# A change to a kernel

A Trainium2 kernel in raw Bass. Each change is traced through the code before it is run; then its result is given, and at the end why.

## The inputs

From the reference program:

~~~python
D_MODEL = 1024
BATCH = 1
SEQ = 1024
DEPTH = 1
CHUNK = 64
N_META = 16
HEAD_DIM = 64
SB_HEADS = 8
SWA_HEADS = 8
SWA_KV_HEADS = 2
SWA_GROUP = SWA_HEADS // SWA_KV_HEADS
SB_WIDTH = SB_HEADS * HEAD_DIM
SWA_WIDTH = SWA_HEADS * HEAD_DIM
SWA_KV_WIDTH = SWA_KV_HEADS * HEAD_DIM
MIX_WIDTH = SB_WIDTH + SWA_WIDTH
IN_WIDTH = 3 * SB_WIDTH + SWA_WIDTH + 2 * SWA_KV_WIDTH
IN_SPLITS = (SB_WIDTH, 2 * SB_WIDTH, 3 * SB_WIDTH, 3 * SB_WIDTH + SWA_WIDTH,
             3 * SB_WIDTH + SWA_WIDTH + SWA_KV_WIDTH)
SB_BLOCK = 128
WINDOW = 128
WINDOW_CHUNKS = WINDOW // CHUNK
ROPE_THETA = 10000.0
PEER_HEADS = 8
PEER_N_KEYS = 128
PEER_N_EXPERTS = PEER_N_KEYS * PEER_N_KEYS
PEER_KEY_DIM = 128
PEER_HALF = PEER_KEY_DIM // 2
PEER_TOPK = 16
PEER_TOKEN_BLOCK = 128
RMS_EPS = 1e-6
kernel_name = 'hybrid_stickbreak_swa_sink_peer_block'
_drawn_inputs = setup_inputs
def setup_inputs(seed: int = 0) -> dict:
    key = jax.random.key(seed)
    ks = jax.random.split(key, 16)
    f32 = jnp.float32
    nrm = lambda k, shape, s: jax.random.normal(k, shape, f32) * s
    return {
        'x': nrm(ks[0], (BATCH, SEQ, D_MODEL), 1.0),
        'meta_tokens': nrm(ks[1], (N_META, D_MODEL), 1.0),
        'ln_mix': 1.0 + nrm(ks[2], (DEPTH, D_MODEL), 0.02),
        'w_in': nrm(ks[3], (DEPTH, D_MODEL, IN_WIDTH), D_MODEL ** -0.5),
        'sb_out_norm': 1.0 + nrm(ks[4], (DEPTH, SB_WIDTH), 0.02),
        'swa_out_norm': 1.0 + nrm(ks[5], (DEPTH, SWA_WIDTH), 0.02),
        'sinks': nrm(ks[6], (DEPTH, SWA_HEADS), 0.5),
        'w_out': nrm(ks[7], (DEPTH, MIX_WIDTH, D_MODEL), MIX_WIDTH ** -0.5),
        'ln_ffn': 1.0 + nrm(ks[8], (DEPTH, D_MODEL), 0.02),
        'peer_query': nrm(ks[9], (DEPTH, D_MODEL, PEER_HEADS * PEER_KEY_DIM), D_MODEL ** -0.5),
        'peer_sub_keys': nrm(ks[10], (DEPTH, PEER_HEADS, 2, PEER_N_KEYS, PEER_HALF), PEER_HALF ** -0.5),
        'expert_u': nrm(ks[11], (DEPTH, PEER_N_EXPERTS, D_MODEL), D_MODEL ** -0.5),
        'expert_v': nrm(ks[12], (DEPTH, PEER_N_EXPERTS, D_MODEL), 0.1),
        'final_norm': 1.0 + nrm(ks[13], (D_MODEL,), 0.02),
    }
def setup_inputs(seed=0):
    import zlib
    import numpy as np
    out = dict(_drawn_inputs(seed))
    spreads = {}
    factors = {'sb_out_norm': 17.387,
     'swa_out_norm': 16.875,
     'sinks': 8.0,
     'ln_ffn': 30.244,
     'final_norm': 7.559}
    for name, (base, spread) in spreads.items():
        noise = np.random.default_rng([zlib.crc32(name.encode()), seed]).standard_normal(out[name].shape)
        drawn = base * np.exp(spread * noise) if base else spread * noise
        out[name] = __import__('jax').numpy.asarray(drawn.astype(out[name].dtype))
    for name, factor in factors.items():
        out[name] = (out[name] * factor).astype(out[name].dtype)
    return out
~~~

## The kernel

This version passes the check below. Parts that the changes do not touch are left out, as marked.

~~~python
from contextlib import ExitStack
import numpy as np
import concourse.bass as bass
from concourse import mybir
F32 = mybir.dt.float32
U32 = mybir.dt.uint32
ALU = mybir.AluOpType
ACT = mybir.ActivationFunctionType
AX = mybir.AxisListType
P = 128
D = 1024
SEQ = 1024
# ... lines 13 to 15 left out
PAIRS = HEADS // 2
DC = D // P
# ... lines 18 to 44 left out
GW = 2 * P
# ... lines 46 to 56 left out
LOGS, SOFT, LATER = 2, 4, 4
WEIGHTS = {f: LOGS + (step if each > 1 else 2 * step) for f, (step, each) in LATE_STEP.items()}
Z_BANKS = (2, 4, 5, 3)
ZB = len(Z_BANKS)
LKB = 6
def since(start, each, b, first):
    start += sum(each(LATE_OF[i]) for i in range(first))
    return each(first) * b + (start - each(first) * first)
def unit_base(b, first):
    return since(len(FIRST_UNITS), lambda f: len(LATE[f][1]), b, first)
def add_base(b, first):
    return since(sum(j < NT for _, j in FIRST_UNITS), lambda f: sum(j < NT for _, j in LATE[f][1]), b, first)
def out_base(b, first):
    return since(0, lambda f: LATE[f][1][-1][0] + 1, b, first)
def loads_of(f, m, units=None):
    return sum(1 + (j == NT) for _, j in LATE[f][1][m:units:LKB])
def late_units(first, group):
    return [u for u, at in enumerate(LATE_AT[first]) if at == group]
def last_of(first, i):
    return max(u for u, unit in enumerate(LATE[first][1]) if unit[0] == i)
SPANS = ((0, 512), (512, 512), (SEQ, META))
KEY_PARTS = (((0, 2), (2, 6)), ((1, 3), (3, 7)))
AHEAD = 2
QA, KA, QB = range(3)
CHUNKS = ([(QB, p, 0, 1) for p in range(PAIRS)] + [(m, p, 0, 1) for p in range(PAIRS) for m in (QA, KA)]
# ... lines 82 to 103 stand in the diff
C_ID, C_TRI, C_ONES, C_M01, C_MNEG, C_PERM = (P * i for i in range(6))
C_IOTA = 6 * P
C_WM = C_IOTA + NC
C_GAIN = C_WM + 2 * WIN
C_LNM = C_GAIN + 8
C_ID64 = C_LNM + DC
C_ALL = C_ID64 + HALF
class Own:
    def __init__(self, engine, semaphore):
        self.engine, self.semaphore, self.n = engine, semaphore, 0
    def link(self, instruction):
        self.n += 1
        instruction.then_inc(self.semaphore, 1)
        self.engine.wait_ge(self.semaphore, self.n)
    def settle(self):
        if self.n:
            self.engine.wait_ge(self.semaphore, self.n)
            self.engine.sem_clear(self.semaphore)
            self.n = 0
def block_program(nc, x, meta, w_chunks, w_v, w_kb, consts, rope_cs, w_out, sinks, ln_ffn, fnorm,
                  w_query, keys_t, experts, out):
    with ExitStack() as ctx:
        def sb(name, words):
            return ctx.enter_context(nc.sbuf_tensor(name, [P, words], F32))
        def sem(name):
            return ctx.enter_context(nc.semaphore(name))
# ... lines 130 to 137 left out
        def grid(view, a):
            return view.rearrange("p (a n) -> p a n", a=a)
        ps = ctx.enter_context(nc.psum_tensor("ps", [P, 8, 512], F32))
# ... lines 141 to 150 left out
        lnmix = cst[:, C_LNM:C_LNM + DC]
        ident64 = cst[:, C_ID64:C_ID64 + HALF]
        lnb = sb("lnb", D)
        fnb = sb("fnb", D)
        keysT = grid(sb("keysT", PH * NKEYS), PH)
        r_uv = sb("r_uv", NB * 2 * D)
        uv = grid(r_uv[:, :], NB)
        xnT_v, vall_v, xt_v = parts(r_uv, [DC * SEQ, (NT + 1) * VW, 2 * D])
        xnT = xnT_v.rearrange("p (b c n) -> p b c n", b=SEQ // GW, c=DC)
        vall, xt = grid(vall_v, NT + 1), grid(xt_v, 2)
        cs_at = DC * SEQ + (NT + 1) * VW
        xnM = grid(r_uv[:, cs_at + 2 * L:cs_at + 2 * L + DC * META], DC)
        cos, sin = parts(r_uv[:, cs_at:cs_at + 2 * L], [L, L])
        faz_v, fw_v = parts(vall_v[:, 2 * VW:NT * VW], [2 * GW * 2, 2 * GW * 2])
        ropt = r_uv[:, 6 * 2 * D:6 * 2 * D + GW]
        faz, fw = grid(faz_v, 2), grid(fw_v, 2)
        r_wo = sb("r_wo", DC * D)
        wout = grid(r_wo[:, :], DC)
        wkb_v, xTc_v = parts(r_wo, [DC * P, 2 * D])
        wkb = grid(wkb_v, DC)
        xTc = xTc_v.rearrange("p (u c n) -> p u c n", u=2, c=DC)
        r_wq = sb("r_wq", DC * D)
        wq = grid(r_wq[:, :], DC)
        wv = grid(r_wq[:, 0:DC * VW], DC)
        hnrep_v = sb("hnrep", GRP * D)
        hnrep = grid(hnrep_v[:, :], GRP)
        h2cur = sb("h2cur", D)
        wchunk = [grid(view, DC) for view in (hnrep[:, 0, :], hnrep[:, 1, :], h2cur[:, :])]
# ... lines 179 to 182 left out
        gid = [grid(view, GRP) for view in (gid_v[:, 0:P], gid_v[:, P:2 * P], perm)]
        r_wk = sb("r_wk", 12320)
        (pT_v, ssb_v, sq_v, qT_v, hs, hnn, in_v, topv_v, topf_v, cs_v, ci_v,
         lw1_v, tops_v, posf_v, idxf, idx1, g1, actv, gn, idx0, g0) = parts(r_wk, [
             2048, 2048, D, D, D, D, 512 + P + 512, 256, 256, PH * NC, PH * NC,
             512, K, K, K, K, K, K, K, K, K])
        TOP_AT = 2 * 2048 + 4 * D + 512 + P + 512
        pT = pT_v.rearrange("p (a h n) -> p a h n", a=2, h=8)
        s_all = grid(pT_v, 2 * PH)
        ssb = grid(ssb_v[:, 0:HEADS * WIN], HEADS)
        sq = grid(sq_v, 8)
        hnT = grid(sq_v, DC)
        half = TOPK // 2 * NC
        eq_pT, eq_ssb = (
            grid(view[:, 0:2 * step], 2)[:, :, 0:half].rearrange("p u (k n) -> p u k n", n=NC)
            for view, step in ((pT_v, PH * NKEYS), (ssb_v, half)))
        qT = grid(qT_v, PH)
        ob = grid(qT_v[:, 0:512], 4)
        qb_v, vown, oa_v = parts(in_v, [512, P, 512])
        qb = grid(qb_v, 4)
        oa = grid(oa_v, 4)
        topv, topf = grid(topv_v, 16), grid(topf_v, 16)
        topi = grid(topf_v.bitcast(U32), 16)
        cs, ci = grid(cs_v, PH), grid(ci_v, PH)
        tops, posf = grid(tops_v, PH), grid(posf_v, PH)
        pos = grid(posf_v.bitcast(U32), PH)
        gates, gn3 = (g0, g1), grid(gn, PH)
        idxf3 = grid(idxf, PH)
        idx = (idx0.bitcast(U32), idx1.bitcast(U32))
        lq_v, *lkv = parts(in_v, [512] + [2 * P] * 2)
        lq = grid(lq_v, 2)
        lkv += parts(sq_v, [2 * P] * (LKB - 2))
        lsp_v, lacc_v, lo_v = parts(ssb_v, [2 * 512, 512, 512])
        lsp, lacc, lo = lsp_v.rearrange("p (u h n) -> p u h n", u=2, h=2), grid(lacc_v, 2), grid(lo_v, 2)
        lsp2_v, lw0_v = parts(qT_v, [512, 512])
        lsp3 = (lsp[:, 0, :, :], lsp[:, 1, :, :], grid(lsp2_v, 2))
        lw = (grid(lw0_v, 2), grid(lw1_v, 2))
        kbx, kbt = pT_v[:, 0:L], ssb_v[:, 0:L]
        facc = ssb_v[:, 2 * 512:4 * 512].rearrange("p (u h n) -> p u h n", u=2, h=2)
        fo = grid(qT_v[:, 512:1024], PAIRS)
        q_first, (k_first_v,) = grid(hnn, PAIRS), parts(r_wk[:, TOP_AT:], [PAIRS * (GW + META)])
# ... lines 224 to 229 stand in the diff
            return i % 2 if i < NH else 6 + i % 2
        nssq, nr = small[:, 0:2], small[:, 2:4]
        mx, nmx, se, rs, rden = (small[:, 4 + 8 * i:12 + 8 * i] for i in range(5))
        r2 = small[:, 44:46]
        r3 = small[:, 46:48]
        r4 = small[:, 48:50]
        gsum = mx
        sinkb = small[:, 50:58]
        onecol = small[:, 58:59]
        epscol = small[:, 59:60]
        newton = small[:, 60:64]
        qb_dram = scratch("qb_dram", [P, PAIRS, SEQ])
        kb_dram = scratch("kb_dram", [P, KCOLS])
        vb_dram = scratch("vb_dram", [CHUNK + SEQ, P])
        oa_dram = scratch("oa_dram", [P, PAIRS, SEQ])
        lq_dram = scratch("lq_dram", [P, PAIRS, SEQ])
        lkv_dram = scratch("lkv_dram", [P, PAIRS, NT, 2 * P])
        lkm_dram = scratch("lkm_dram", [P, PAIRS, META])
        lvm_dram = scratch("lvm_dram", [META, PAIRS, P])
        consts_in, side_in, wv_in, wkb_in = sem("consts_in"), sem("side_in"), sem("wv_in"), sem("wkb_in")
        cs_in, fnb_in = sem("cs_in"), sem("fnb_in")
        x_in = [sem("x_in0"), sem("x_in1")]
        squared, scaled, turned, xT_ready = sem("squared"), sem("scaled"), sem("turned"), sem("xT_ready")
        xT_kept, v_summed, v_kept = sem("xT_kept"), sem("v_summed"), sem("v_kept")
        zeroed, k_summed, k_kept, k_turned, k_roped = (
            sem("zeroed"), sem("k_summed"), sem("k_kept"), sem("k_turned"), sem("k_roped"))
# ... lines 256 to 261 stand in the diff
        oa_first, fo_out = sem("oa_first"), sem("fo_out")
        eps_set = sem("eps_set")
        lq_in, lkv_in = [sem(f"lq_in{i}") for i in range(2)], [sem(f"lkv_in{i}") for i in range(LKB)]
        lz_half, lz_ready, llog_ready, lsp_ready, ltri_done, lacc_ready, lw_ready, lw_used = (
            sem("lz_half"), sem("lz_ready"), sem("llog_ready"), sem("lsp_ready"), sem("ltri_done"),
            sem("lacc_ready"), sem("lw_ready"), sem("lw_used"))
        lo_ready, lo_out = sem("lo_ready"), [sem(f"lo_out{i}") for i in range(2)]
        wout_in, wq_in = sem("wout_in"), sem("wq_in")
        wout_scaled = sem("wout_scaled")
        tile_in, score_done, max_ready, exp_ready, p_ready = (
            sem("tile_in"), sem("score_done"), sem("max_ready"), sem("exp_ready"), sem("p_ready"))
        pt_done, pt_kept_a, pt_kept_v, ob_done, ob_ready, ssq_done, r2_ready = (
            sem("pt_done"), sem("pt_kept_a"), sem("pt_kept_v"), sem("ob_done"), sem("ob_ready"),
            sem("ssq_done"), sem("r2_ready"))
        mix_done, h2_ready, h2_squared, hn_ready = (
            sem("mix_done"), sem("h2_ready"), sem("h2_squared"), sem("hn_ready"))
        hnT_done, hnT_kept, qT_done, qT_kept, key_done, key_kept = (
            sem("hnT_done"), sem("hnT_kept"), sem("qT_done"), sem("qT_kept"), sem("key_done"),
            sem("key_kept"))
        oa_in, gate_in, gate_exp, routed = sem("oa_in"), sem("gate_in"), sem("gate_exp"), sem("routed")
        rows_in = [sem(f"rows_in{i}") for i in range(NB)]
        idx_ready, dotted, diag_ready, rows_used = (
            sem("idx_ready"), sem("dotted"), sem("diag_ready"), sem("rows_used"))
        hs_in = sem("hs_in")
        gate_in2, gate_exp2, routed2, idx_ready2 = (
            sem("gate_in2"), sem("gate_exp2"), sem("routed2"), sem("idx_ready2"))
        gid_ready = sem("gid_ready")
        h2_copied, h2_free, h3_ready, h3_squared, out_ready, out_done = (
            sem("h2_copied"), sem("h2_free"), sem("h3_ready"), sem("h3_squared"), sem("out_ready"),
            sem("out_done"))
        passed = {}
        for name in ("pe", "act", "dve", "pool", "sp"):
            passed[name] = sem("passed_" + name)
        act_own, dve_own = sem("act_own"), sem("dve_own")
        def gate(eng, name, semaphore, value):
            eng.wait_ge(semaphore, value)
            eng.sem_inc(passed[name], 1)
# ... lines 299 to 301 left out
        def _(sp_eng):
# ... lines 303 to 314 left out
            e.dma_start(sinkb[:, :], sinks.partition_broadcast(P)).then_inc(side_in, 16)
            e.dma_start(lnb[:, :], ln_ffn.partition_broadcast(P)).then_inc(side_in, 16)
# ... lines 317 to 322 left out
            def load_chunk(c):
                m, p, t0, t1 = CHUNKS[c]
                e.dma_start(chunk_home(c), w_chunks[m, p]).then_inc(
                    chunk_in[c % WB] if c < TAIL else tail_in[c - TAIL], 16)
# ... lines 327 to 339 left out
            def store_piece(i):
                m, p, tb, c = PIECES[i]
                t0 = GW * tb
                if m == QB:
                    s = STAGED.index(i)
                    e.wait_ge(q_roped, TURNED.index(i) + 1)
                    e.dma_start(qb_dram[:, p, t0:t0 + GW], stage[s % STB]).then_inc(stage_out[s % STB], 16)
                elif tb:
                    s = STAGED.index(i)
                    e.wait_ge(proj_kept, i + 1)
                    if m == QA:
                        e.dma_start(lq_dram[:, p, t0:t0 + GW], stage[s % STB]).then_inc(stage_out[s % STB], 16)
                    else:
                        e.dma_start(lkv_dram[:, p, 2 * tb:2 * tb + 2, 0:P], grid(stage[s % STB], 2)
                                    ).then_inc(stage_out[s % STB], 16)
                elif m == KA:
                    e.wait_ge(proj_kept, i + 1)
                    e.dma_start(lkv_dram[:, p, 0:2, 0:P], grid(k_first[:, p, 0:GW], 2)).then_inc(kf_out, 16)
                    e.dma_start(lkm_dram[:, p, :], k_first[:, p, GW:GW + META]).then_inc(kf_out, 16)
# ... lines 359 to 368 left out
            for s in range(NS + 2):
                if s - 1 in PIECE_AT:
                    i = PIECE_AT[s - 1]
                    m, p, tb, c = PIECES[i]
                    if CHUNK_END[c] == i and c + WB < TAIL:
                        e.wait_ge(proj_summed, i + 1)
                        load_chunk(c + WB)
                    if m != QB:
                        store_piece(i)
                if s - 2 in PIECE_AT and PIECES[PIECE_AT[s - 2]][0] == QB:
                    store_piece(PIECE_AT[s - 2])
                if s == 7:
                    e.wait_ge(side_out, 16 * 6)
                    for m in range(STB):
                        e.wait_ge(stage_out[m], 16)
                    load_window(0)
                    load_rows(0)
                if s == 34:
                    e.wait_ge(lw_used, len(FIRST_UNITS))
                    e.wait_ge(lacc_ready, sum(j < NT for _, j in FIRST_UNITS))
                    e.wait_ge(qT_done, PH)
                    for c in range(TAIL, TAIL + 3):
                        load_chunk(c)
                if s == 2:
                    e.wait_ge(k_summed, 3)
                    e.wait_ge(xT_kept, NT + 1 + AHEAD)
                if 2 <= s < 2 + DC:
                    e.dma_start(wout[:, s - 2, :], w_out[:, s - 2, :]).then_inc(wout_in, 16)
                if 2 + DC <= s < 2 + 2 * DC:
                    e.dma_start(wq[:, s - 2 - DC, :], w_query[:, s - 2 - DC, :]).then_inc(wq_in, 16)
                for p in range(PAIRS):
                    if s == (18, 18, 21, 21)[p]:
                        e.wait_ge(oa_first, p + 1)
                        e.dma_start(oa_dram[:, p, P:GW], fo[:, p, :]).then_inc(fo_out, 16)
            for m in range(STB):
                e.wait_ge(stage_out[m], 16 * sum(i < NH for i in STAGED[m::STB]))
            e.wait_ge(kf_out, 16 * 2 * PAIRS)
            e.wait_ge(v_out, 16 * 2 * PAIRS)
            e.wait_ge(fo_out, 16 * PAIRS)
            e.sem_inc(h2_free, 1)
# ... lines 409 to 419 stand in the diff
                pairs = units[-1][0] + 1
                def pair_of(i):
                    return bass.ds(2 * (b - first) + i, 1) if first else slice(i, i + 1)
                def load_queries(i):
                    e.dma_start(lq[:, i % 2:i % 2 + 1, :], lq_dram[:, pair_of(i), GW * g:GW * g + GW]
                                ).then_inc(lq_in[i % 2], 16)
                def store_out(i):
                    gate(e, "sp", lo_ready, ob_ + i + 1)
                    e.dma_start(oa_dram[:, pair_of(i), GW * g:GW * g + GW], lo[:, i % 2:i % 2 + 1, :]
                                ).then_inc(lo_out[i % 2], 16)
                gate(e, "sp", mix_done, 4 * b + 8)
                load_queries(0)
                load_queries(1)
# ... lines 433 to 438 stand in the diff
                    if j < NT:
                        e.dma_start(grid(lkv[m], 1), lkv_dram[:, pair_of(i), j:j + 1, :].rearrange("p o j c -> p (o j) c")
                                    ).then_inc(lkv_in[m], 16)
                    else:
                        e.dma_start(grid(lkv[m][:, 0:META], 1), lkm_dram[:, pair_of(i), :]).then_inc(lkv_in[m], 16)
                        e.dma_start(grid(lkv[m][0:META, P:2 * P], 1), lvm_dram[:, pair_of(i), :]
                                    ).then_inc(lkv_in[m], 16)
                    for p in range(pairs):
                        if u == last_of(first, p) + LKB:
                            if p + 2 < pairs:
                                load_queries(p + 2)
                            store_out(p)
                gate(e, "sp", lw_used, ub + len(units))
                load_window(b + 2)
                for p in range(pairs):
                    if last_of(first, p) + LKB >= len(units):
                        store_out(p)
                gate(e, "sp", lo_out[0], 8 * (ob_ + pairs))
                gate(e, "sp", lo_out[1], 8 * (ob_ + pairs))
                load_first_half(b + 2)
            def store_block(b):
                e.wait_ge(out_ready, b + 1)
                e.dma_start(out[P * b:P * b + P, :], h2cur[:, :]).then_inc(out_done, 16)
            for b in range(NT):
                if b:
                    store_block(b - 1)
                    e.wait_ge(out_done, 16 * b)
                    e.sem_inc(h2_free, 1)
# ... lines 467 to 472 stand in the diff
                    gate(e, "sp", mix_done, 4 * b + 8)
                    load_window(b + 2)
                    load_first_half(b + 2)
            store_block(NT - 1)
            e.wait_ge(out_done, 16 * NT)
        @block.gpsimd
        def _(pool):
            g = nc.gpsimd
            pool.sem_inc(xT_kept, AHEAD)
            g.memset(g1, 0.0).then_inc(zeroed, 1)
            def keep_xT(n, u, rows, into):
                gate(pool, "pool", xT_ready, n + 1 + AHEAD)
                g.tensor_copy(into, xTc[:, u, :, 0:rows]).then_inc(xT_kept, 1)
            with g.Fori(0, NT // 2) as m:
                for u in range(2):
                    keep_xT(2 * m + u, u, P,
                            xnT[:, bass.ds(m, 1), :, P * u:P * u + P].rearrange("p o c n -> p (o c) n"))
            keep_xT(NT, 0, META, xnM[:, :, :])
            def add_to(acc, sp, c0, own):
                if own:
                    i = g.tensor_copy(acc[:, :, c0:c0 + P], sp[:, :, c0:c0 + P])
                if c0 + own < GW:
                    i = g.tensor_tensor(acc[:, :, c0 + own:GW], acc[:, :, c0 + own:GW], sp[:, :, c0 + own:GW], ALU.add)
                return i
            for u, (p, j) in enumerate(FIRST_UNITS):
# ... lines 498 to 511 left out
            opens = {1: (q_roped, len(TURNED)), 2: (proj_summed, NH), NARROW: (proj_summed, NP)}
            def gathers_of(b, late=None):
                for k in range(K):
# ... lines 515 to 522 left out
                    gate(pool, "pool", rows_used, G + (3 if 6 <= G < GRP * NARROW else 1))
# ... lines 524 to 532 left out
        def _(act):
# ... lines 534 to 546 left out
            def front(n, u, rows, m):
# ... lines 548 to 550 left out
                rsqrt_mean(nr[0:rows, u:u + 1], nssq[0:rows, u:u + 1], D).then_inc(squared, 1)
# ... lines 552 to 568 left out
            for i, (c0, w) in enumerate(SPANS):
# ... lines 570 to 573 left out
            def keep_piece(i):
                m, p, tb, c = PIECES[i]
                if tb == 0 and m != QB:
                    into = (q_first if m == QA else k_first)[:, p, :]
                else:
                    s = STAGED.index(i)
                    into = stage[s % STB]
                    if s >= STB:
                        gate(act, "act", stage_out[s % STB], 16 * (s // STB))
                w = GW + META if m == KA and tb == 0 else GW
                act.wait_ge(proj_summed, i + 1)
                a.activation(into, ps[:, piece_bank(i), 0:w], ACT.Copy, scale=1.0 if m == KA else QSCALE).then_inc(proj_kept, 1)
# ... lines 586 to 622 left out
            def tile_step(step, t):
# ... lines 624 to 629 left out
                elif step == "pT":
                    for i in range(2):
                        act.wait_ge(pt_done, 4 * t + i + 1)
# ... lines 633 to 635 left out
                elif step == "ob":
                    act.wait_ge(ob_done, t + 1)
                    a.activation(sq[:, 4:8, :], grid(ps[:, 6, :], 4), ACT.Square)
                    a.activation(ob[:, :, :], grid(ps[:, 6, :], 4), ACT.Copy)
                elif step == "oa":
# ... lines 641 to 645 left out
                elif step == "h2sq":
                    act.wait_ge(h2_ready, t + 1)
                    link(a.activation(hnn, hs[:, :], ACT.Square, accum_out=r3[:, 0:1]))
                    rsqrt_mean(r3[:, 1:2], r3[:, 0:1], D).then_inc(h2_squared, 1)
                elif step == "r2":
                    act.wait_ge(ssq_done, t + 1)
                    rsqrt_mean(r2, ps[:, 7, 0:2], HEADS * HD).then_inc(r2_ready, 1)
                elif step == "hnT":
# ... lines 654 to 657 left out
                elif step[0] == "qT":
# ... lines 659 to 661 left out
                elif step[0] == "keys":
                    for m, (i, bank) in enumerate(KEY_PARTS[step[1]]):
# ... lines 664 to 666 left out
                elif step == "gexp":
                    act.wait_ge(gate_in, t + 1)
                    a.activation(gn[:, 0:K // 2], gn[:, 0:K // 2], ACT.Exp).then_inc(gate_exp, 1)
                elif step == "gexp2":
# ... lines 671 to 673 left out
            for s in range(NS + 1):
                if s - 1 in PIECE_AT:
                    keep_piece(PIECE_AT[s - 1])
# ... lines 677 to 683 left out
                if s in at0:
                    tile_step(at0[s], 0)
                if s in (30, 31):
                    if s == 30:
                        gate(act, "act", fo_out, 16 * PAIRS)
                    for part in range(2):
                        tile_step(({30: "qT", 31: "keys"}[s], part), 0)
                if s == FIRST_AT:
                    act.wait_ge(wout_in, 16 * DC)
                if FIRST_AT <= s < FIRST_AT + DC:
                    last = a.activation(wout[:, s - FIRST_AT, :], wout[:, s - FIRST_AT, :], ACT.Copy,
                                        scale=mixgain[:, s - FIRST_AT:s - FIRST_AT + 1])
                    if s == FIRST_AT + DC - 1:
                        last.then_inc(wout_scaled, 1)
            at = {5: "exp", 8: "pT", 10: "ob", 11: "oa", 13: "r2", 16: "h2sq", 19: "hnT", 24: ("qT", 0),
                  26: ("keys", 0), 28: ("qT", 1), 30: ("keys", 1), 50: "gexp"}
            def finish(b):
                act.wait_ge(h3_ready, b + 2)
                link(a.activation(ssb_v[:, 0:D], h2cur[:, :], ACT.Square, accum_out=r4[:, 0:1]))
                rsqrt_mean(r4[:, 1:2], r4[:, 0:1], D).then_inc(h3_squared, 1)
            def experts_of(b, more, late=None):
                for n in range(NG):
                    act.wait_ge(dotted, K * b + GRP * (n + 1))
                    link(a.activation(actv[:, GRP * n:GRP * n + GRP], actv[:, GRP * n:GRP * n + GRP], ACT.Gelu))
                    act.wait_ge(gid_ready, NG * b + n + 1)
# ... lines 709 to 716 stand in the diff
                        tile_step(at[n], b + 1)
                    if n == 24:
                        tile_step("gexp2", b)
                    if late is not None and (late_units(late, n - WEIGHTS[late]) or late_units(late, n - LOGS)):
                        log_exp_table()
                        for u in late_units(late, n - WEIGHTS[late]):
                            late_weights(b, late, u)
                        for u in late_units(late, n - LOGS):
                            late_logs(b, late, u)
            own.settle()
            for b in range(NT):
                experts_of(b, b < NT - 1, LATE_OF[b] if b < len(LATE_OF) else None)
            finish(NT - 1)
        @block.vector
        def _(dve):
            v = nc.vector
            own = Own(dve, dve_own)
            link = own.link
            dve.sem_inc(xT_ready, AHEAD)
            dve.sem_inc(h3_ready, 1)
            v.memset(onecol, 1.0)
            v.memset(epscol, EPS).then_inc(eps_set, 1)
            dve.wait_ge(consts_in, 16)
            def polish(r, sums, n):
                rows, w = r.shape
# ... lines 742 to 747 left out
            def front(n, u, rows):
                dve.wait_ge(squared, n + 1)
                polish(nr[0:rows, u:u + 1], nssq[0:rows, u:u + 1], D)
                v.tensor_scalar(xt[0:rows, u, :], xt[0:rows, u, :], nr[0:rows, u:u + 1], None, ALU.mult
                                ).then_inc(scaled, 1)
            def back(n, u, rows):
# ... lines 754 to 756 left out
                for c in range(0, DC, 4):
# ... lines 758 to 779 left out
            for i, (c0, w) in enumerate(SPANS):
# ... lines 781 to 784 left out
            def rope_piece(i):
                m, p, tb, c = PIECES[i]
                n = TURNED.index(i)
# ... lines 788 to 790 left out
                link(rotate(stage[STAGED.index(i) % STB], ropt, ps[:, 6 + n % 2, 0:GW], slice(GW * tb, GW * tb + GW)))
                dve.sem_inc(q_roped, 1)
            def softplus(u, sp, az, z, c0, own_):
                i = v.scalar_tensor_tensor(out=sp[:, :, c0:GW], in0=z, scalar=0.0, in1=az, op0=ALU.max, op1=ALU.add)
                if own_:
                    link(i)
                    i = v.tensor_tensor(sp[:, :, c0:c0 + P], sp[:, :, c0:c0 + P],
# ... lines 798 to 809 left out
            def first_out(p):
                place, base = 7 - p // 2, GW * (p % 2)
                v.tensor_copy(oa[:, p, :], ps[:, place, base:base + P])
                v.tensor_copy(fo[:, p, :], ps[:, place, base + P:base + GW]).then_inc(oa_first, 1)
            def late_softplus(b, first, u):
                g, units = LATE[first]
                r, c0, own_ = extent(g, units[u][1])
                sp = lsp3[u % 3][0:r, :, :]
                dve.wait_ge(llog_ready, unit_base(b, first) + u + 1)
                softplus(u, sp, sp[:, :, c0:GW], bank(u, r, c0), c0, own_)
# ... lines 820 to 853 left out
            def tile_step(step, t):
# ... lines 855 to 870 left out
                elif step == "norm":
# ... lines 872 to 876 left out
                elif step == "pT":
                    for i in range(2):
                        dve.wait_ge(pt_done, 4 * t + i + 3)
                        last = v.tensor_copy(pT[:, 1, 4 * i:4 * i + 4, :], grid(ps[:, 4 + i, :], 4))
                    last.then_inc(pt_kept_v, 1)
                elif step == "r2":
                    dve.wait_ge(r2_ready, t + 1)
                    polish(r2, ps[:, 7, 0:2], HEADS * HD)
                elif step == "h2":
# ... lines 886 to 890 left out
                    v.scalar_tensor_tensor(out=hg, in0=ps[:, 4:6, :], scalar=r2[:, 1:2], in1=hg,
                                           op0=ALU.mult, op1=ALU.add).then_inc(h2_ready, 1)
                elif step == "hn":
                    dve.wait_ge(h2_squared, t + 1)
                    polish(r3[:, 1:2], r3[:, 0:1], D)
                    v.scalar_tensor_tensor(out=hnn, in0=hs, scalar=r3[:, 1:2], in1=lnb[:, :],
                                           op0=ALU.mult, op1=ALU.mult).then_inc(hn_ready, 1)
                elif step[0] == "cands":
                    tile_step(("scores", step[1]), t)
                    tile_step(("numbers", step[1]), t)
                elif step[0] in ("scores", "numbers"):
# ... lines 902 to 914 left out
                elif step[0] == "gate":
# ... lines 916 to 920 left out
                elif step[0] == "routed":
# ... lines 922 to 932 left out
                elif step[0] == "top":
# ... lines 934 to 936 left out
                elif step[0] == "pick":
# ... lines 938 to 958 left out
            for s in range(NS + 2):
                if s - 2 in PIECE_AT and PIECES[PIECE_AT[s - 2]][0] == QB:
                    rope_piece(PIECE_AT[s - 2])
# ... lines 962 to 973 left out
            dve.wait_ge(proj_summed, CHUNK_END[TAIL - 1] + 1)
# ... lines 975 to 978 left out
            def finish(b):
                dve.wait_ge(h3_squared, b + 1)
                polish(r4[:, 1:2], r4[:, 0:1], D)
                dve.wait_ge(fnb_in, 16)
                v.scalar_tensor_tensor(out=h2cur[:, :], in0=h2cur[:, :], scalar=r4[:, 1:2], in1=fnb[:, :],
# ... lines 984 to 995 left out
            def experts_of(b, more, late=None):
# ... lines 997 to 1001 left out
                for n in range(NG + 1):
                    if n < NG:
                        for k in range(GRP * n, GRP * n + GRP):
                            slot = SLOT[K * b + k]
                            dve.wait_ge(rows_in[slot], 16 * VISIT[K * b + k])
                            v.tensor_tensor_reduce(uv[:, slot, 0:D], uv[:, slot, 0:D], hnrep[:, k % GRP, :], 1.0, 0.0,
# ... lines 1008 to 1035 left out
        def _(pe):
# ... lines 1037 to 1040 left out
            def front(n, u, rows):
                pe.wait_ge(xT_ready, n + 1)
                pe.wait_ge(scaled, n + 1)
                for c in range(DC):
# ... lines 1045 to 1047 left out
            def back(n, u, rows):
                pe.wait_ge(v_kept, n + 1)
                pe.wait_ge(xT_ready, n + 1 + AHEAD)
                for bank, c0, w in ((4 + 2 * u, 0, 512), (5 + 2 * u, 512, P)):
                    for c in range(DC):
                        last = t_.matmul(ps[0:rows, bank, 0:w], xTc[:, u, c, 0:rows], wv[:, c, c0:c0 + w],
                                         start=c == 0, stop=c == DC - 1)
# ... lines 1055 to 1057 left out
            with t_.Fori(0, NT // 2 - 1) as m:
                front(2 * m + 1, 1, P)
                back(2 * m, 0, P)
                front(2 * m + 2, 0, P)
                back(2 * m + 1, 1, P)
            front(NT - 1, 1, P)
            back(NT - 2, 0, P)
            front(NT, 0, META)
            back(NT - 1, 1, P)
            back(NT, 0, META)
            pe.wait_ge(wkb_in, 16)
            pe.wait_ge(xT_kept, NT + 1 + AHEAD)
            for i, (c0, w) in enumerate(SPANS):
                for c in range(DC):
                    into = grid(ps[:, i, 0:w], 2) if w > META else ps[:, i, 0:w]
                    tokens = xnT[:, 2 * i:2 * i + 2, c, :] if w > META else xnM[:, c, :]
                    last = t_.matmul(into, wkb[:, c, :], tokens, start=c == 0, stop=c == DC - 1)
                last.then_inc(k_summed, 1)
            pe.wait_ge(v_kept, NT + 1 + AHEAD)
            for i, (c0, w) in enumerate(SPANS):
                pe.wait_ge(k_kept, i + 1)
                t_.matmul(ps[:, 3 + i, 0:w], perm, kbx[:, c0:c0 + w], start=True, stop=True).then_inc(k_turned, 1)
            def sum_piece(i):
                m, p, tb, c = PIECES[i]
                if CHUNK_START[c] == i and c < TAIL:
# ... lines 1083 to 1093 stand in the diff
                if m == KA and tb == 0:
                    for c in range(DC):
                        last = t_.matmul(ps[:, place, GW:GW + META], w[:, c, :], xnM[:, c, :], start=c == 0,
                                         stop=c == DC - 1)
                last.then_inc(proj_summed, 1)
            def turn_piece(i):
                n = TURNED.index(i)
                if n >= 2:
                    gate(pe, "pe", q_roped, n - 1)
                pe.wait_ge(proj_kept, i + 1)
                t_.matmul(ps[:, 6 + n % 2, 0:GW], perm, stage[STAGED.index(i) % STB], start=True, stop=True
                          ).then_inc(q_turned, 1)
            def bank(u, r, c0, c1=GW):
                return grid(ps[0:r, Z_BANKS[u % ZB], :], 2)[:, :, c0:c1]
            def unit_scores(u, h, r, c0, k, q):
                rows = slice(HD * h, HD * h + HD)
                t_.matmul(bank(u, r, c0)[:, h, :], k[rows, 0:r], q[rows, c0:GW], start=h == 0, stop=False,
                          skip_group_check=True).then_inc((lz_half, lz_ready)[h], 1)
            def unit_later(u, r, c0, own, sp, acc):
                rest = c0 + own
                last = t_.matmul(bank(u, r, c0), negtri[0:r, 0:r], sp[0:r, :, c0:GW], start=False,
                                 stop=not own and rest == GW, skip_group_check=True)
                if own:
                    last = t_.matmul(bank(u, r, c0, rest), ident, maskneg.unsqueeze(1).to_broadcast([P, 2, P]),
                                     start=False, stop=rest == GW, skip_group_check=True)
# ... lines 1119 to 1190 left out
            def tile_step(step, t):
# ... lines 1192 to 1201 left out
                elif step == "pT":
                    pe.wait_ge(p_ready, t + 1)
                    for own, w in ((0, PREV), (1, P)):
                        for i in range(2):
# ... lines 1206 to 1208 left out
                            last.then_inc(pt_done, 1)
                elif step == "pv":
# ... lines 1211 to 1218 left out
                    last.then_inc(ob_done, 1)
                elif step == "ssq":
# ... lines 1221 to 1225 left out
                elif step[0] == "mix":
# ... lines 1227 to 1235 left out
                elif step == "hnT":
                    pe.wait_ge(hn_ready, t + 1)
                    for c in range(DC):
# ... lines 1239 to 1242 left out
                elif step[0] == "query":
                    h = step[1]
                    if h == 0:
                        pe.wait_ge(wq_in, 16 * DC)
                        pe.wait_ge(hnT_kept, 2 * t + 2)
                    for c in range(DC):
                        last = t_.matmul(ps[:, 4 + h // 4, P * (h % 4):P * (h % 4) + P], wq[:, c, P * h:P * h + P],
                                         hnT[:, c, :], start=c == 0, stop=c == DC - 1)
                    last.then_inc(qT_done, 1)
                elif step[0] == "keys":
# ... lines 1253 to 1262 left out
            for s in range(NS + 1):
# ... lines 1264 to 1270 left out
                for h in range(2):
                    for u in (2 * c, 2 * c + 1):
                        if 0 <= u < len(FIRST_UNITS):
                            first_scores(u, h)
                for step in at0.get(s, ()):
                    tile_step(step, 0)
                if s in PIECE_AT:
                    sum_piece(PIECE_AT[s])
                if s - 1 in PIECE_AT and PIECES[PIECE_AT[s - 1]][0] == QB:
                    turn_piece(PIECE_AT[s - 1])
            at = {3: ["scores"], 7: ["pT"], 9: ["pv"], 10: [("mix", 0)], 11: [("mix", 1)], 12: ["ssq", ("mix", 2)],
                  13: [("mix", 3)], 18: ["hnT"], 29: [("keys", 1)]}
            at.update({20 + h: [("query", h)] for h in range(PH)})
            at[25].append(("keys", 0))
            def experts_of(b, more, late=None):
                for n in range(NG):
                    if late is not None:
                        for u in late_units(late, n):
                            late_scores(b, late, u, 0)
                    if n == 0:
                        pe.wait_ge(h3_ready, b + 1)
                    pe.wait_ge(diag_ready, K * b + GRP * n + GRP)
                    for i in range(2):
                        for j in range(GRP):
                            slot = SLOT[K * b + GRP * n + j]
                            last = t_.matmul(ps[HALF * j:HALF * j + HALF, i, :], uv[:, slot, 0:HALF],
# ... lines 1297 to 1304 stand in the diff
                    if late is not None:
                        for u in late_units(late, n - LATER):
                            late_later(b, late, u)
                        for u in late_units(late, n - WEIGHTS[late] - 1):
                            late_weigh(b, late, u)
                        for u in late_units(late, n):
                            late_scores(b, late, u, 1)
            for b in range(NT):
                experts_of(b, b < NT - 1, LATE_OF[b] if b < len(LATE_OF) else None)
def constants():
    f = np.float32
    s, t = np.arange(P)[:, None], np.arange(P)[None, :]
    c = np.zeros((P, C_ALL), f)
    c[:, C_ID:C_ID + P] = s == t
    c[:, C_TRI:C_TRI + P] = -(s >= t).astype(f)
    c[:, C_ONES:C_ONES + P] = -1
    c[:, C_M01:C_M01 + P] = s < t
    c[:, C_MNEG:C_MNEG + P] = np.where(s < t, 0, NEG)
    c[:, C_PERM:C_PERM + P] = s == (t // HD) * HD + (t + HD // 2) % HD
    c[:, C_IOTA:C_IOTA + NC] = np.arange(NC)
    c[:, C_ID64:C_ID64 + HALF] = s % HALF == np.arange(HALF)[None, :]
    part = np.concatenate([[0] * META, [1] * CHUNK, [2] * CHUNK, [3] * CHUNK])[None, :]
    chunk = s // CHUNK
    seen = (part == 0) | (part == 1 + chunk) | (part == 2 + chunk)
    c[:, C_WM:C_WM + WIN] = np.where(seen & (part != 1), 0, NEG)
# ... lines 1330 to 1339 left out
def kernel(x, meta_tokens, ln_mix, w_in, sb_out_norm, swa_out_norm, sinks, w_out, ln_ffn, peer_query,
# ... lines 1341 to 1350 left out
    w_chunks = np.stack([np.stack([rows(m[:, P * i:P * i + P]) for i in range(PAIRS)]) for m in (qa, ka, qb)])
# ... lines 1352 to 1355 left out
    consts[:, C_LNM:C_LNM + DC] = np.asarray(ln_mix)[0].reshape(DC, P).T
    keys_t = np.asarray(peer_sub_keys)[0].transpose(1, 3, 0, 2).reshape(P, PH, NKEYS)
    given = [
        ("x", np.asarray(x)[0]), ("meta", np.asarray(meta_tokens)), ("w_chunks", w_chunks),
        ("w_v", rows(np.concatenate([va, vb], axis=1))), ("w_kb", rows(kb)), ("consts", consts),
        ("rope_cs", rope_table()), ("w_out", rows(w_out)), ("sinks", np.asarray(sinks)[0]),
        ("ln_ffn", np.asarray(ln_ffn)[0]), ("fnorm", np.asarray(final_norm)),
# ... lines 1363 to 1370 left out
    out = nc.dram_tensor("result", (SEQ, D), F32, kind="ExternalOutput").ap()
    block_program(nc, *args, out)
    got = run_bass_kernel_spmd(nc, [arrays], core_ids=[0]).results[0]["result"]
    return got.reshape(1, SEQ, D)
~~~

## The check

Each version is built for the chip and then run in the instruction-level simulator with its race detector on. The run must end, and the outputs must be finite and agree with the reference within bounds. A version can fail by a data race, a semaphore race, a deadlock, NaN or inf, wrong values, a read of memory that it has not written, or a refusal by the build. The simulator fills memory that was never written with NaN and refuses most reads of bytes that still belong to an earlier tile. The race detector takes semaphore waits and drains, with what follows from them, as order. Queue order serves between TensorE's matmuls and transposes, except in the row-tile case below; on another engine it does not order a compute instruction's write after an earlier compute instruction's read, whatever the distance. It also counts as data races, when nothing orders them, two engines on one PSUM bank and 32-partition quadrant, reads included; two matmuls from different row tiles of one tiling mode into one bank and quadrant; and two Pool instructions in which different Q7 cores both read or both write the same 16 partitions, the cores being counted from each operand's start partition. A wait on an engine's compute instruction covers its earlier compute instructions. Most reads of SBUF or PSUM bytes last written under another tensor's name are refused, padding included.

## Change 1, to the kernel above

~~~diff
--- before.py
+++ after.py
@@ -82,22 +82,24 @@
           + [(QA, 0, 1, 4), (KA, 0, 1, 4), (QA, 1, 1, 4), (KA, 1, 1, 4), (QA, 2, 1, 4)]
           + [(QB, p, 1, 4) for p in range(PAIRS)] + [(KA, 2, 1, 4), (QA, 3, 1, 4), (KA, 3, 1, 4)])
 TAIL = len(CHUNKS) - 3
-PIECES = ([(m, p, tb, c) for c, (m, p, t0, t1) in enumerate(CHUNKS[:TAIL]) for tb in range(t0, t1)]
-          + [CHUNKS[c][:2] + (1, c) for c in range(TAIL, TAIL + 3)]
-          + [CHUNKS[c][:2] + (tb, c) for c in range(TAIL, TAIL + 3) for tb in (2, 3)])
+TWICE = (14, 15, 16)
+PIECES = ([(m, p, tb, c) for c, (m, p, t0, t1) in enumerate(CHUNKS[:TAIL]) for tb in range(t0, 2 if c in TWICE else t1)]
+          + [CHUNKS[c][:2] + (1, c) for c in range(TAIL, TAIL + 3)])
+NH = len(PIECES)
+PIECES += [CHUNKS[c][:2] + (tb, c) for c in (*range(TAIL, TAIL + 3), *TWICE) for tb in (2, 3)]
 NP = len(PIECES)
-NH = NP - 6
+BESIDE = {n: NH + i for i, n in enumerate((0, 1, 2, 3, 4, 5, 14, 16, 17, 18, 19, 20))}
 WB = 3
 STB = 4
 STAGED = [i for i, (m, p, tb, c) in enumerate(PIECES) if m == QB or tb]
 TURNED = [i for i, (m, p, tb, c) in enumerate(PIECES) if m == QB]
 K_PIECE = {p: i for i, (m, p, tb, c) in enumerate(PIECES) if m == KA and tb == 0}
-CHUNK_END = {c: i for i, (m, p, tb, c) in enumerate(PIECES)}
+CHUNK_END = {c: i for i, (m, p, tb, c) in enumerate(PIECES[:NH])}
 CHUNK_START = {c: i for i, (m, p, tb, c) in reversed(list(enumerate(PIECES)))}
-GAP = (26, 32)
-PIECE_AT = {i + (GAP[1] - GAP[0] if i >= GAP[0] else 0): i for i in range(NH)}
+BARE = (13, 16, 19, 24, *range(25, 32))
+PIECE_AT = dict(zip([s for s in range(NH + len(BARE)) if s not in BARE], range(NH)))
 NS = max(PIECE_AT) + 1
-NARROW = 9
+NARROW = 24
 SLOT = [2 * ((2, 3, 0)[m % 3] if m < NARROW else (1, 2, 3, 0)[(m - NARROW) % 4]) + j
         for m in range(NT * NG) for j in range(GRP)]
 VISIT = [SLOT[:G + 1].count(slot) for G, slot in enumerate(SLOT)]
@@ -224,6 +226,7 @@
         k_first = grid(k_first_v, PAIRS)
         stage = [view[:, GW * u:GW * u + GW] for view in (lw1_v, fnb) for u in range(2)]
         tail_chunk = [grid(view, DC) for view in (ssb_v[:, 0:D], ssb_v[:, D:2 * D], sq_v)]
+        twice_chunk = [grid(view, DC) for view in (ssb_v[:, D:2 * D], pT_v[:, 0:D], pT_v[:, D:2 * D])]
         def chunk_home(c):
             return wchunk[c % WB] if c < TAIL else tail_chunk[c - TAIL]
         def piece_bank(i):
@@ -256,6 +259,7 @@
         side_out, v_out, kf_out = sem("side_out"), sem("v_out"), sem("kf_out")
         chunk_in = [sem(f"chunk_in{i}") for i in range(WB)]
         tail_in = [sem(f"tail_in{i}") for i in range(3)]
+        twice_in = [sem(f"twice_in{i}") for i in range(3)]
         stage_out = [sem(f"stage_out{i}") for i in range(STB)]
         proj_summed, proj_kept, q_turned, q_roped = (
             sem("proj_summed"), sem("proj_kept"), sem("q_turned"), sem("q_roped"))
@@ -409,11 +413,18 @@
             gate(e, "sp", mix_done, 4)
             load_window(1)
             load_first_half(1)
-            for i in range(NH, NP):
+            for i in range(NH, NH + 6):
                 store_piece(i)
-            e.dma_start(fnb[:, :], fnorm.partition_broadcast(P)).then_inc(fnb_in, 16)
-            for m in range(STB):
-                e.wait_ge(stage_out[m], 16 * len(STAGED[m::STB]))
+            def load_twice():
+                for m, c in enumerate(TWICE):
+                    gate(e, "sp", *((pt_done, 8), (ob_done, 2), (ob_done, 2))[m])
+                    e.dma_start(twice_chunk[m], w_chunks[CHUNKS[c][:2]]).then_inc(twice_in[m], 16)
+            def store_rest():
+                for i in range(NH + 6, NP):
+                    store_piece(i)
+                for m in range(STB):
+                    e.wait_ge(stage_out[m], 16 * len(STAGED[m::STB]))
+                e.dma_start(fnb[:, :], fnorm.partition_broadcast(P)).then_inc(fnb_in, 16)
             def late_moves(b, first):
                 g, units = LATE[first]
                 ub, ob_ = unit_base(b, first), out_base(b, first)
@@ -433,6 +444,8 @@
                 for u, (i, j) in enumerate(units):
                     m = u % LKB
                     if u == 2:
+                        if b == 0:
+                            store_rest()
                         gate(e, "sp", qT_done, PH * b + 2 * PH)
                     if u >= LKB:
                         gate(e, "sp", lw_used, ub + u - LKB + 1)
@@ -467,6 +480,8 @@
                 if b < NT - 1:
                     e.wait_ge(h2_copied, b + 1)
                     load_rows(b + 1)
+                if b == 0:
+                    load_twice()
                 if b < len(LATE_OF):
                     late_moves(b, LATE_OF[b])
                 elif b + 2 < NT:
@@ -709,8 +724,8 @@
                     for k in range(GRP * n, GRP * n + GRP):
                         a.activation(uv[:, SLOT[K * b + k], 0:HALF], gid[(NG * b + n) % 3][:, k % GRP, :], ACT.Copy,
                                      scale=actv[:, k:k + 1]).then_inc(diag_ready, 1)
-                    if b == 0 and 1 <= n <= NP - NH:
-                        keep_piece(NH + n - 1)
+                    if b == 0 and n - 1 in BESIDE:
+                        keep_piece(BESIDE[n - 1])
                     if n == 1 and b:
                         finish(b - 1)
                     if more and n in at:
@@ -1083,11 +1098,15 @@
                     gate(pe, "pe", chunk_in[c % WB], 16 * (c // WB + 1))
                 elif CHUNK_START[c] == i:
                     gate(pe, "pe", tail_in[c - TAIL], 16)
+                elif c in TWICE and tb == 2:
+                    gate(pe, "pe", twice_in[TWICE.index(c)], 16)
                 if i >= 2:
                     gate(pe, "pe", proj_kept, i - 1)
                 if i == NH:
                     gate(pe, "pe", q_roped, len(TURNED))
-                w, place = chunk_home(c), piece_bank(i)
+                if i == NH + 7:
+                    gate(pe, "pe", h2_ready, 2)
+                w, place = twice_chunk[TWICE.index(c)] if i >= NH + 6 else chunk_home(c), piece_bank(i)
                 for c in range(DC):
                     last = t_.matmul(ps[:, place, 0:GW], w[:, c, :], xnT[:, tb, c, :], start=c == 0,
                                      stop=c == DC - 1)
@@ -1297,8 +1316,8 @@
                                              uv[:, slot, D + 512 * i:D + 512 * i + 512], start=n == 0, stop=n == NG - 1)
                             if i == 1:
                                 last.then_inc(rows_used, 1)
-                    if b == 0 and n < NP - NH:
-                        sum_piece(NH + n)
+                    if b == 0 and n in BESIDE:
+                        sum_piece(BESIDE[n])
                     if more:
                         for step in at.get(n, ()):
                             tile_step(step, b + 1)
~~~

### Trace

1. Hunks in order.
- Constants: `TWICE`, `PIECES`, `NH`, `BESIDE`, `CHUNK_END`, `BARE`, `PIECE_AT` and `NARROW` 9→24, which drives `SLOT` and `VISIT`.
- `twice_chunk`: views of `ssb_v[:, D:2*D]` and of both halves of `pT_v`.
- `twice_in`: three new semaphores.
- SP: `load_twice`, `store_rest`, and the `fnb` load moved into the latter. They are called at `u == 2` and before `late_moves(0)`.
- ACT: `keep_piece(BESIDE[n - 1])`.
- PE `sum_piece`: gates on `twice_in` and on `h2_ready`, and the choice of `w`.
- PE experts: `sum_piece(BESIDE[n])`.

2. Piece counts. Chunks 0–11 give 12 pieces, 12–13 give 6, 14–16 give 3, 17–20 give 12 and the tail gives 3, so NH = 36 (old 42). Then 6 + 6 more give NP = 48. BESIDE has 12 keys, so pieces 36–47 are all placed: 36–41 at n = 0–5, 42 at 14, 43 at 16, 44–47 at 17–20. Pieces 42,43 are chunk 14, 44,45 chunk 15, 46,47 chunk 16, each with tb 2,3. No piece is lost.

3. `PIECE_AT`: `range(47)` minus 11 bare steps leaves 36 steps, the last being 46, so NS = 47 (old 48). Could a prologue step fall off the end? `FIRST_AT` and `at0` are left out. The scaled `wout` feeds tile 0's mix, which must precede `qT` at s = 30, so `FIRST_AT + 7` is below 30. The DVE's last steps are not printed; nothing shown loses one.

4. Chunk loads. `CHUNK_END` is 18, 19, 20 for chunks 14, 15, 16, and these trigger loads of 17, 18, 19 after `proj_summed` 19, 20, 21. Chunk 17 overwrites `h2cur`, which held chunk 14. Its second use at piece 42 therefore needs a reload, and `w` is `twice_chunk[...]` from `i >= NH + 6` = 42. Chunk 17 ends at 23 and loads 20. `CHUNK_START[14]` = 18, so piece 42 falls to `elif c in TWICE and tb == 2` and waits `twice_in[0]` ≥ 16. Pieces 44 and 46 wait likewise. The tail pieces start at 33 and are loaded at s = 34, before s = 44.

5. Rotation through banks 6,7. Piece 21 is summed at s = 32 and turned at s = 33 into bank 6, which ACT's keys step at s = 31 read. The turn waits `proj_kept` 22, incremented by ACT after that step. A wait on an engine's compute instruction covers its earlier compute instructions, so it is ordered.

6. `xnT` lifetime. Each tb takes 8·256 = 2048 words, one uv slot, so tb 2,3 are slots 2,3, SLOT block 1. Slots 0,1 open at group 2 on `(proj_summed, NH)`; every piece from 36 on has tb 2 or 3, so that is sound. Block 1 is first used at m = 24, opened by `(proj_summed, NP)` = 48, which PE reaches at n = 20.

7. Slot reuse across the change. m = 21, 22, 23 use blocks 2, 3, 0 and m = 24, 25, 26, 27 use 1, 2, 3, 0. Each of blocks 2, 3, 0 then has distance 4, that is eight slots, fitting the `+ 1` branch from G = 48. For 6 ≤ G < 48 the distance is six slots and the gate is `+ 3`. 24 % 3 = 0, as 9 % 3 was, so the sequence joins cleanly.

8. Does Pool stalling at m = 24 starve PE at n = 20? Groups to 23 precede it in Pool's order and depend only on `rows_used` three groups back. No cycle.

9. PSUM bank 6, piece 42, n = 14. `proj_kept` ≥ 41 covers piece 40. Tile 1's `ob` activation reads bank 6 at ACT n = 10. PE's `ssq` and mix at n = 10–13 consume `sq` and `ob`, which those activations write; their exact waits are left out.

10. Bank 7, piece 43, n = 16. ACT and DVE read `ps[:, 7, 0:2]` in r2. The gate `h2_ready` ≥ 2 follows the DVE's polish in program order and, through `r2_ready`, ACT's read. Deadlock there? DVE's h2 needs mix at PE n = 13 and rows already released, so no.

11. Could `hnT` at n = 18 land in banks 6,7 beside piece 45? Its banks are left out; no printed line puts it there. Queries use 4,5. The keys use 6,7 only from n = 25, after piece 47 at n = 20; ACT keeps piece 47 at n = 21, ahead of its keys step, though PE's wait for that is among the unprinted keys lines.

12. `twice_chunk[0]`, ssb words 1024–2047. `pt_done` 8 means tile 1's transposes have read ssb. `tail_chunk[1]` was last read by pieces at n ≤ 5, earlier on PE. Other users include `lacc` and `lo`, in late work, while `eq_ssb` starts at word 0 with 2·`half` words. `LATE_AT` is left out, but SP issues the late loads only after mix (n = 13), and late scores share bank 2 with mix and keys. ACT's square in `finish` uses 0:D from b = 1 only.

13. `twice_chunk[1]`, `[2]` cover all of `pT_v`. `ob_done` 2 ends tile 1's pT reads. The next `s_all` write is ACT keys at n = 26, behind PE's key matmuls at 25, behind piece 47 at 20. Does `eq_pT` run on DVE in n = 10–20? The selecting lines are left out. Both equality buffers exist, and the new views avoid the low half of ssb, where `eq_ssb` lies.

14. Stage buffers. Piece i has staged number i − 8, so 42–47 are 34–39. Piece 44 (stage 0) needs number 32 stored, which is in `range(NH, NH + 6)`. Piece 46 (stage 2) needs number 34, that is piece 42, stored by `store_rest`. SP reaches it after mix_done 8 and two ungated unit loads, before PE n = 20. Then `store_piece(42)` waits `proj_kept` 43 (ACT n = 15). The chain moves forward only.

15. Stages 0,1 lie in `lw1_v`, `lw[1]` for late unit 1. Formerly SP's stage waits preceded the query loads; now units 0 and 1 load first. Is the lw1 write still behind the stage reads? Unit 2's load follows `store_rest`. With one unit per step, WEIGHTS = LOGS + 2·step, so ACT does logs(2) one step before weights(1); those logs need scores(2), hence `lkv_in[2]`. With two per step, weights(1) needs `ltri_done`, and PE issues scores(2) before later(1) if step ≤ 4. `LATE_STEP` is not printed.

16. `fnb`: its load follows all `stage_out` waits, and DVE waits `fnb_in` ≥ 16 in `finish`, first in b = 1. The load is issued in b = 0.

17. Semaphores: each `twice_in` gets one increment of 16. Everything fits existing allocations. New operands are SBUF views of the same shape as `chunk_home`.

18. Weighing: no printed line yields a fault. The riskiest new access is the reload of chunks 15 and 16 into `pT_v`, bounded by `ob_done` 2 before and by the key matmuls after; next comes `lw1`, closed by unit 2's load behind `store_rest`. What remains open lies in unprinted lines (hnT's banks, `eq_pT` timing, `LATE_STEP`), so the forecast is a pass, with a data race as the main alternative.

Verdict before the run: it passes the check (chance of passing: 73 in 100).

### Result

The version passed the check. It also gave the right result on a Trainium2 chip.

## Why change 1 passed

A near version failed with a data race:

~~~text
PsumBankConflict: PSUM bank conflict (core 0): PE WRITE(ps) and the earlier DVE READ(ps) both use PSUM bank 6, partitions 0-31, and nothing orders them: the earlier instruction is DVE instruction #150 and engine PE is only synchronized with DVE instructions through #149.
Prior Instruction I-11730 : DVE TensorTensor wait:S[q_turned]>=5 out=[dt.float32@r_uv_set+12288:[[16384, 128], [1, 256]]] in=[dt.float32@ps_set+3072:[[4096, 128], [1, 256]], dt.float32@r_uv_set+15248:[[16384, 128], [1, 256]]] op=AluOpType.mult 
[cut]
~~~

From that version to this one:

~~~diff
--- before.py
+++ after.py
@@ -97,5 +97,5 @@
 CHUNK_END = {c: i for i, (m, p, tb, c) in enumerate(PIECES[:NH])}
 CHUNK_START = {c: i for i, (m, p, tb, c) in reversed(list(enumerate(PIECES)))}
-BARE = (13, 16, 19, 24, *range(26, 32))
+BARE = (13, 16, 19, 24, *range(25, 32))
 PIECE_AT = dict(zip([s for s in range(NH + len(BARE)) if s not in BARE], range(NH)))
 NS = max(PIECE_AT) + 1
~~~

The tightest place is PSUM bank 6 in the prologue. Its users include tile 0's steps and the turned query pieces, which use `ps[:, 6 + n % 2, 0:GW]`. Piece 21 is the fifth entry of `TURNED`, n = 4, so it turns into bank 6 and DVE's `rope_piece` reads it there.

With `BARE = (13, 16, 19, 24, *range(25, 32))`, piece 21 is summed at s = 32, turned at 33 and roped at 34. ACT's tile 0 keys step, which reads bank 6 through `KEY_PARTS`, is at s = 31. The turn comes after it through `proj_kept` 22. The next turn into bank 6, n = 6, has `gate(pe, "pe", q_roped, n - 1)`, value 5, so it follows the rope's read. Piece 36 waits for all of `q_roped`.

The near version left 25 out of `BARE`. Piece 21 was then summed at 25, turned at 26 and roped at 27. The message's DVE read waits `q_turned` >= 5, reads offset 3072 (bank 6) and writes `r_uv` at 12288, which is `ropt`: this rope. A PE write to bank 6 followed that was ordered only through DVE #149, not #150. The writer is not named; likely a tile 0 step before s = 32, such as the keys, since turns carry the `q_roped` gate. The rule is the check's: two engines on one bank and quadrant need an order.

The trace in hindsight. The forecast was right. Step 5 came nearest: it placed piece 21 at s = 32 behind the keys step. It closed only the earlier read against the turn, and left out the rope's read against the next PE write to bank 6, where the near version failed. Step 18 named `pT_v` and `lw1` as the riskiest instead.

Step 8 is false in "depend only on `rows_used` three groups back": `opens` also holds group 1 for `q_roped` and group 2 for `proj_summed` 36, as step 6 partly said. Both values are reached in the prologue, so no cycle follows.

Steps 3, 9, 11, 12, 13 and 15 rested on left-out lines. The pass settles, for this version, their doubts about prologue steps, hnT's banks, `lacc`, `eq_pT` and `lw1`, without showing which line orders each.

To carry over. When pieces are moved among prologue steps that share a PSUM bank with tile work, list for each moved piece the last reader of its bank and check that the next TensorE writer waits on that reader, as well as checking the access before it.
